# A change to a kernel

A Trainium2 kernel in Tile for eight cores. Each change is traced through the code before it is run; then its result is given, and at the end why.

## The inputs

From the reference program:

~~~python
D_MODEL = 1024
BATCH = 1
SEQ = 1024
DEPTH = 1
CHUNK = 64
N_MIXERS = 3
RMS_EPS = 1e-6
POOL_WINDOWS = (2, 4, 8, 16)
POOL_GROUPS = 4
POOL_GROUP_DIM = D_MODEL // POOL_GROUPS
GDN_HEADS = 8
GDN_HEAD_DIM = D_MODEL // GDN_HEADS
GDN_CONV = 4
FOX_HEADS = 8
FOX_HEAD_DIM = D_MODEL // FOX_HEADS
FOX_BLOCK = 128
MOE_GROUPS = 4
MOE_EXPERTS_PER_GROUP = 4
MOE_EXPERTS = MOE_GROUPS * MOE_EXPERTS_PER_GROUP
MOE_TOP_K = 2
MOE_D_FF = D_MODEL // 2
kernel_name = "hybrid_pool_gdn_fox_hmoe"
~~~

The reference program's inputs, by name, type and shape, before any split over the cores:

~~~text
x: bfloat16 [1, 1024, 1024]
norm_mix_g: bfloat16 [1, 1024]
norm_ffn_g: bfloat16 [1, 1024]
pool_w_in: bfloat16 [1, 1024, 1024]
pool_w_grp: bfloat16 [1, 4, 256, 256]
pool_scale: bfloat16 [1, 1024]
gdn_w_in: bfloat16 [0, 1024, 4112]
gdn_conv_w: bfloat16 [0, 4, 3072]
gdn_a_log: bfloat16 [0, 8]
gdn_dt_bias: bfloat16 [0, 8]
gdn_norm_g: bfloat16 [0, 128]
gdn_w_out: bfloat16 [0, 1024, 1024]
fox_w_in: bfloat16 [0, 1024, 4104]
fox_b_f: bfloat16 [0, 8]
fox_q_norm_g: bfloat16 [0, 128]
fox_k_norm_g: bfloat16 [0, 128]
fox_w_out: bfloat16 [0, 1024, 1024]
moe_w_group: bfloat16 [1, 1024, 4]
moe_b_group: bfloat16 [1, 4]
moe_w_router: bfloat16 [1, 1024, 16]
moe_b_router: bfloat16 [1, 16]
moe_w_gate: bfloat16 [1, 16, 1024, 512]
moe_w_up: bfloat16 [1, 16, 1024, 512]
moe_w_down: bfloat16 [1, 16, 512, 1024]
~~~

## The kernel

This version passes the check below.

~~~python
import ml_dtypes
import numpy as np
from contextlib import ExitStack
import concourse.bass as bass
import concourse.tile as tile
from concourse import mybir
from concourse.masks import make_identity
from concourse.replica_groups import CoreAddress, get_dma_mask_from_physical, logical_to_physical_core_id
F32 = mybir.dt.float32
BF16 = mybir.dt.bfloat16
U32 = mybir.dt.uint32
I32 = mybir.dt.int32
ACT = mybir.ActivationFunctionType
ALU = mybir.AluOpType
AX = mybir.AxisListType
ENG = mybir.EngineType
CAP = 32
QCOL = ((0, 256), (256, 512), (512, 768), (768, 1024))
NQ = len(QCOL)
EPS = 1e-6
WINDOWS = (2, 4, 8, 16)
def input_shard_spec():
    ax = ("core_a", "core_b", "hbm")
    return {
        "moe_w_gate": (None, ax, None, None),
        "moe_w_up": (None, ax, None, None),
        "moe_w_down": (None, ax, None, None),
    }
BW = 128 + 16 + 16
def pool_tables():
    t = np.zeros((2, 128, 4, BW), np.float64)
    for v in range(2):
        for g, w in enumerate(WINDOWS):
            for i in range(128):
                n = min(i + 1, w) if v == 0 else w
                for r in range(max(0, i - w + 1), i + 1):
                    t[v, r, g, i] += 1.0 / n
                t[v, i, g, i] -= 1.0
            if v:
                for row in range(128):
                    for i in range(16):
                        if row % 16 - 16 > i - w:
                            t[v, row, g, 128 + i] = 1.0 / w
    b = t.astype(ml_dtypes.bfloat16)
    b[:, :, :, 144:160] = (t[:, :, :, 0:16] - b[:, :, :, 0:16].astype(np.float64)).astype(ml_dtypes.bfloat16)
    return b.reshape(2, 128, 4 * BW)
def kernel(tc, ins, outs):
    nc = tc.nc
    V, S, G, T, SP = nc.vector, nc.scalar, nc.gpsimd, nc.tensor, nc.sync
    x, out = ins["x"], outs[0]
    out2 = out[0] if len(out.shape) == 3 else out
    with ExitStack() as es:
        cst = es.enter_context(tc.sbuf_pool(name="cst", bufs=1))
        wrk = es.enter_context(tc.sbuf_pool(name="wrk", bufs=2))
        psp = es.enter_context(tc.psum_pool(name="psp", bufs=3))
        psx = es.enter_context(tc.psum_pool(name="psx", bufs=1))
        def sb(shape, dt, name):
            return cst.tile(shape, dt, name=name)
        def ps(shape, dt=F32):
            return psp.tile(shape, dt, name="ps", tag="ps")
        pas = [psx.tile([128, 2, 8, CAP], F32, name=f"pa{i}") for i in range(2)]
        pr = psx.tile([128, 20], F32, name="pr")
        pcs = [psx.tile([128, 512], F32, name=f"pc{i}") for i in range(2)]
        es.enter_context(tc.manual_schedule())
        xs = sb([128, 1024], BF16, "xs")
        xh = sb([16, 1024], BF16, "xh")
        win = [sb([128, 8, 256], BF16, f"win{g}") for g in range(4)]
        wgrp = sb([128, 4, 2, 256], BF16, "wgrp")
        win_v = ins["pool_w_in"][0].rearrange("(p k) c -> p k c", k=8)
        bt = sb([128, 4, BW], BF16, "bt")
        bt_d = nc.inline_tensor(pool_tables(), name="pool_tab")
        g1u = sb([128, 8], BF16, "g1u")
        scb = sb([128, 1024], BF16, "scb")
        vec = sb([128, 2, 8], BF16, "vec")
        wra = sb([128, 8, 4], BF16, "wra")
        wrb = sb([128, 8, 16], BF16, "wrb")
        bias = sb([128, 20], BF16, "bias")
        wg = [sb([128, 8, 512], BF16, f"wg{j}") for j in range(2)]
        wu = [sb([128, 8, 512], BF16, f"wu{j}") for j in range(2)]
        wd = [sb([128, 4, 1024], BF16, f"wd{j}") for j in range(2)]
        def load_win(g, k0=0, k1=8, eng=SP):
            eng.dma_start(out=win[g][:, k0:k1], in_=win_v[:, k0:k1, g * 256:(g + 1) * 256])
        def load_up(t, nm, j, eng):
            return eng.dma_start(out=t[:].rearrange("p (g e) c -> p g (e c)", g=4),
                                 in_=ins[nm][0, j].rearrange("(g p e) c -> p g (e c)", g=4, p=128))
        def load_dn(j, eng):
            return eng.dma_start(out=wd[j][:], in_=ins["moe_w_down"][0, j].rearrange("(f p) c -> p f c", p=128))
        gpe = "(g p e) -> p g e"
        S.dma_start(out=g1u[:], in_=ins["norm_mix_g"][0].rearrange("(p k) -> p k", k=8))
        S.dma_start(out=vec[:, 0].rearrange("p (g e) -> p g e", g=4), in_=ins["norm_ffn_g"][0].rearrange(gpe, g=4, p=128))
        pid = SP.partition_id()
        SP.dma_start(out=xs[:], in_=x[0, bass.ds(pid * 128, 128), :])
        SP.dma_start(out=xh[:], in_=x[0, bass.ds(((pid + 7) % 8) * 128 + 112, 16), :])
        load_win(3, 0, 4)
        load_win(3, 4, 8)
        load_win(1)
        SP.dma_start(out=bt[:].rearrange("p g c -> p (g c)"), in_=bt_d[bass.ds((pid + 7) // 8, 1)].rearrange("v p c -> (v p) c"))
        SP.dma_start(out=wgrp[:], in_=ins["pool_w_grp"][0].rearrange("g (p e) c -> p g e c", e=2))
        load_win(2)
        SP.dma_start(out=scb[:], in_=ins["pool_scale"][:, :].broadcast_to([128, 1024]))
        load_win(0)
        load_up(wg[0], "moe_w_gate", 0, SP)
        load_up(wu[0], "moe_w_up", 0, SP)
        load_dn(0, SP)
        onesb = sb([128, 128], BF16, "onesb")
        V.memset(onesb[:], 1.0)
        wtile = sb([128, 512], BF16, "wtile")
        V.memset(wtile[:], 0.0)
        epst = sb([128, 1], F32, "epst")
        V.memset(epst[:], EPS)
        onef = sb([16, 128], F32, "onef")
        V.memset(onef[:], 1.0)
        for t in pas:
            V.memset(t[:], 0.0)
        warm = sb([128, 2], F32, "warm")
        S.activation(out=warm[:, 0:1], in_=epst[:], func=ACT.Sqrt)
        def dummy(n):
            for _ in range(n):
                pw = ps([128, 512])
                T.matmul(pw[:], lhsT=wtile[:, 0:128], rhs=wtile[:], start=True, stop=True)
        dummy(7)
        G.dma_start(out=wra[:].rearrange("p (g e) c -> p g (e c)", g=4), in_=ins["moe_w_group"][0].rearrange("(g p e) c -> p g (e c)", g=4, p=128))
        G.dma_start(out=wrb[:].rearrange("p (g e) c -> p g (e c)", g=4), in_=ins["moe_w_router"][0].rearrange("(g p e) c -> p g (e c)", g=4, p=128))
        G.dma_start(out=vec[:, 1].rearrange("p (g e) -> p g e", g=4), in_=ins["pool_scale"][0].rearrange(gpe, g=4, p=128))
        idb = sb([128, 128], BF16, "idb")
        G.affine_select(out=idb[:], in_=onesb[:], pattern=[[1, 128]], compare_op=ALU.is_equal,
                        fill=0.0, base=0, channel_multiplier=-1)
        rep = sb([16, 8, 16], F32, "rep")
        G.affine_select(out=rep[:], in_=onef[:].rearrange("p (a b) -> p a b", a=8), pattern=[[0, 8], [1, 16]],
                        compare_op=ALU.is_equal, fill=0.0, base=0, channel_multiplier=-1)
        G.dma_start(out=bias[:, 0:4], in_=ins["moe_b_group"][0:1, :].broadcast_to([128, 4]))
        G.dma_start(out=bias[:, 4:20], in_=ins["moe_b_router"][0:1, :].broadcast_to([128, 16]))
        upt = sb([128, 128], BF16, "upt")
        G.affine_select(out=upt[:], in_=onesb[:], pattern=[[1, 128]], compare_op=ALU.is_gt,
                        fill=0.0, base=0, channel_multiplier=-1)
        io16 = sb([128, 16], F32, "io16")
        G.iota(io16[:], pattern=[[1, 16]], base=0, channel_multiplier=0, allow_small_or_imprecise_dtypes=True)
        iosl = sb([128, CAP], BF16, "iosl")
        G.iota(iosl[:], pattern=[[1, CAP]], base=-128, channel_multiplier=0, allow_small_or_imprecise_dtypes=True)
        L8 = sb([128, 8], F32, "L8")
        V.memset(L8[:], -3.0e38)
        xr = [sb([128, 8, 8, CAP], BF16, f"xr{j}") for j in range(2)]
        yr0 = [sb([128, 2, 512], BF16, f"yr0{b}") for b in range(2)]
        yr1 = [sb([128, 2, c1 - c0], BF16, f"yr1{q}") for q, (c0, c1) in enumerate(QCOL)]
        og = [sb([128, 8, c1 - c0], BF16, f"og{q}") for q, (c0, c1) in enumerate(QCOL)]
        cr = sb([16, 8, 2], F32, "cr")
        ca = sb([16, 8, 16], F32, "ca")
        g1f = sb([128, 8], F32, "g1f")
        V.tensor_copy(g1f[:], g1u[:])
        pm = [ps([128, 4, 128], BF16) for _ in range(2)]
        for k in range(8):
            T.transpose(pm[k // 4][:, k % 4, :], xs[:, k::8], idb[:])
        ph = ps([128, 8, 16], BF16)
        for k in range(8):
            T.transpose(ph[:, k, :], xh[:, k::8], idb[0:16, 0:16])
        ss = sb([128, 2], F32, "ss")
        junk = sb([128, 1024], BF16, "junk")
        S.activation(out=junk[:], in_=xs[:], func=ACT.Square, accum_out=ss[:, 0:1])
        xhi = [sb([128, 4, 128], BF16, f"xhi{i}") for i in range(2)]
        xlo = [sb([128, 4, 128], BF16, f"xlo{i}") for i in range(2)]
        xgh = sb([128, 8, 16], F32, "xgh")
        xhl = sb([128, 8, 32], BF16, "xhl")
        rs1 = sb([128, 2], F32, "rs1")
        xg = sb([128, 4, 128], F32, "xg")
        g1b = [g1f[:, 4 * i:4 * i + 4].unsqueeze(2).broadcast_to([128, 4, 128]) for i in range(2)]
        V.tensor_tensor(out=xhi[0][:], in0=pm[0][:], in1=g1b[0], op=ALU.mult)
        V.tensor_tensor(out=xg[:], in0=pm[1][:], in1=g1b[1], op=ALU.mult)
        V.tensor_tensor(out=xgh[:], in0=ph[:], in1=g1f[:].unsqueeze(2).broadcast_to([128, 8, 16]), op=ALU.mult)
        S.copy(xhi[1][:], xg[:])
        S.copy(xhl[:, :, 0:16], xgh[:])
        for k in range(4):
            V.scalar_tensor_tensor(out=xlo[0][:, k], in0=pm[0][:, k], scalar=g1f[:, k:k + 1], in1=xhi[0][:, k],
                                   op0=ALU.mult, op1=ALU.subtract)
        G.tensor_tensor(out=xlo[1][:], in0=xg[:], in1=xhi[1][:], op=ALU.subtract)
        V.tensor_tensor(out=xhl[:, :, 16:32], in0=xgh[:], in1=xhl[:, :, 0:16], op=ALU.subtract)
        S.activation(out=rs1[:, 0:1], in_=ss[:, 0:1], func=ACT.Sqrt, bias=epst[:], scale=1.0 / 1024)
        V.reciprocal(out=rs1[:, 0:1], in_=rs1[:, 0:1])
        S.activation(out=junk[0:16], in_=xh[:], func=ACT.Square, accum_out=ss[0:16, 1:2])
        prs = ps([128, 1])
        xT = sb([128, 8, 128], BF16, "xT")
        def rstd_halo():
            T.matmul(prs[:], lhsT=rep[:].rearrange("p a b -> p (a b)"), rhs=ss[0:16, 1:2], start=True, stop=True)
            S.activation(out=rs1[:, 1:2], in_=prs[:], func=ACT.Sqrt, bias=epst[:], scale=1.0 / 1024)
            V.reciprocal(out=rs1[:, 1:2], in_=rs1[:, 1:2])
        uh = sb([128, 4, 256], BF16, "uh")
        ul = sb([128, 4, 256], BF16, "ul")
        hh = sb([128, 4, 256], BF16, "hh")
        hl = sb([128, 4, 256], BF16, "hl")
        zh = sb([128, 4, 2, 128], BF16, "zh")
        zl = sb([128, 4, 2, 128], BF16, "zl")
        ssq = sb([128, 4], F32, "ssq")
        wgs = sb([128, 4, 2, 256], BF16, "wgs")
        def u_mm(g):
            pu = pas[(3, 1, 2, 0).index(g) % 2][:].rearrange("p i r c -> p (i r c)")[:, 0:256]
            pv = ps([128, 256])
            def own():
                for k in range(8):
                    T.matmul(pu, lhsT=xhi[k // 4][:, k % 4], rhs=win[g][:, k], start=(k == 0), stop=False)
                for k in range(8):
                    T.matmul(pu, lhsT=xlo[k // 4][:, k % 4], rhs=win[g][:, k], start=False, stop=(k == 7))
            def halo():
                for s in range(2):
                    for j in range(4):
                        T.matmul(pv[32 * j:32 * j + 32], lhsT=xhl[:, 4 * s + j], rhs=win[g][:, 4 * s + j],
                                 start=(s == 0), stop=(s == 1))
            def ev(i, p, a, b):
                S.activation(out=a[:, g], in_=p, func=ACT.Copy, scale=rs1[:, i:i + 1])
                V.scalar_tensor_tensor(out=b[:, g], in0=p, scalar=rs1[:, i:i + 1], in1=a[:, g],
                                       op0=ALU.mult, op1=ALU.subtract)
            if g == 3:
                own()
                halo()
                ev(0, pu, uh, ul)
                rstd_halo()
                ev(1, pv[:], hh, hl)
            else:
                halo()
                own()
                ev(1, pv[:], hh, hl)
                ev(0, pu, uh, ul)
        def z_mm(g):
            pz = ps([128, 2, 128])
            for ct in range(2):
                T.matmul(pz[:, ct], lhsT=uh[:, g, ct::2], rhs=bt[:, g, 0:128], start=True, stop=False)
                T.matmul(pz[:, ct, 0:16], lhsT=hh[:, g, ct::2], rhs=bt[:, g, 128:144], start=False, stop=False)
                T.matmul(pz[:, ct, 0:16], lhsT=hl[:, g, ct::2], rhs=bt[:, g, 128:144], start=False, stop=False)
                if g:
                    T.matmul(pz[:, ct, 0:16], lhsT=uh[:, g, ct::2], rhs=bt[:, g, 144:160], start=False, stop=False)
                T.matmul(pz[:, ct], lhsT=ul[:, g, ct::2], rhs=bt[:, g, 0:128], start=False, stop=True)
            S.copy(zh[:, g], pz[:])
            V.tensor_tensor(out=zl[:, g], in0=pz[:], in1=zh[:, g], op=ALU.subtract)
        def y_mm(g):
            c = slice(g * 256, (g + 1) * 256)
            py = pcs[g // 2][:, g % 2 * 256:g % 2 * 256 + 256]
            T.matmul(py, lhsT=idb[:], rhs=xs[:, c], start=True, stop=False)
            for ct in range(2):
                T.matmul(py, lhsT=zh[:, g, ct, :], rhs=wgs[:, g, ct, :], start=False, stop=(ct == 1))
            for ct in range(2):
                T.matmul(pr[:], lhsT=zh[:, g, ct, :], rhs=qh[:, g, ct, :], start=False, stop=False)
                T.matmul(pr[:], lhsT=zh[:, g, ct, :], rhs=ql[:, g, ct, :], start=False, stop=False)
                T.matmul(pr[:], lhsT=zl[:, g, ct, :], rhs=qh[:, g, ct, :], start=False, stop=(g == 0 and ct == 1))
            S.activation(out=junk[:, c], in_=py, func=ACT.Square, accum_out=ssq[:, g:g + 1])
        vf = sb([128, 2, 8], F32, "vf")
        wf = sb([128, 2, 8, 20], F32, "wf")
        wh = sb([128, 2, 8, 20], BF16, "wh")
        wl = sb([128, 2, 8, 20], BF16, "wl")
        wgT = sb([128, 4, 2, 2, 128], BF16, "wgT")
        qh = sb([128, 4, 2, 20], BF16, "qh")
        ql = sb([128, 4, 2, 20], BF16, "ql")
        def pool_prep():
            G.tensor_copy(vf[:], vec[:])
            G.tensor_tensor(out=vf[:, 1, :], in0=vf[:, 0, :], in1=vf[:, 1, :], op=ALU.mult)
            for i in (1, 0):
                vb = vf[:, i, :].unsqueeze(2)
                G.tensor_tensor(out=wf[:, i, :, 0:4], in0=wra[:], in1=vb.broadcast_to([128, 8, 4]), op=ALU.mult)
                G.tensor_tensor(out=wf[:, i, :, 4:20], in0=wrb[:], in1=vb.broadcast_to([128, 8, 16]), op=ALU.mult)
                G.tensor_copy(wh[:, i], wf[:, i])
                G.tensor_tensor(out=wl[:, i], in0=wf[:, i], in1=wh[:, i], op=ALU.subtract)
            for g in (3, 1, 2, 0):
                G.tensor_tensor(out=wgs[:, g], in0=wgrp[:, g],
                                in1=scb[:, g * 256:(g + 1) * 256].unsqueeze(1).broadcast_to([128, 2, 256]), op=ALU.mult)
        def q_tr(b):
            pt = ps([128, 2, 2, 2, 128], BF16)
            for i in range(2):
                for et in range(2):
                    for ct in range(2):
                        T.transpose(pt[:, i, et, ct, :], wgrp[:, 2 * b + i, ct, et::2], idb[:])
            if b:
                S.copy(wgT[:, 2 * b:2 * b + 2], pt[:])
            else:
                V.tensor_copy(wgT[:, 2 * b:2 * b + 2], pt[:])
        def q_mm():
            pq = ps([128, 4, 2, 20])
            for g in range(4):
                for ct in range(2):
                    for et in range(2):
                        for w in (wh, wl):
                            T.matmul(pq[:, g, ct, :], lhsT=wgT[:, g, et, ct, :], rhs=w[:, 1, 2 * g + et, :],
                                     start=(et == 0 and w is wh), stop=(et == 1 and w is wl))
            V.tensor_copy(qh[:], pq[:])
            V.tensor_tensor(out=ql[:], in0=pq[:], in1=qh[:], op=ALU.subtract)
        def x_tr():
            px = ps([128, 8, 128], BF16)
            for k in range(8):
                T.transpose(px[:, k, :], xs[:, k // 2 * 256 + k % 2:k // 2 * 256 + 256:2], idb[:])
            V.tensor_copy(xT[:], px[:])
        def prx():
            for k in range(8):
                T.matmul(pr[:], lhsT=xT[:, k], rhs=wh[:, 0, k, :], start=(k == 0), stop=False)
                T.matmul(pr[:], lhsT=xT[:, k], rhs=wl[:, 0, k, :], start=False, stop=False)
        u_mm(3)
        u_mm(1)
        pool_prep()
        z_mm(3)
        q_tr(1)
        q_tr(0)
        u_mm(2)
        x_tr()
        z_mm(1)
        q_mm()
        prx()
        y_mm(3)
        u_mm(0)
        z_mm(2)
        y_mm(1)
        z_mm(0)
        y_mm(2)
        y_mm(0)
        ec = es.enter_context(ExitStack())
        cc = ec.enter_context(tc.collective(
            replica_groups=[list(range(8))],
            shared_outs=[t[:] for t in (*xr, *yr0, *yr1, *og, cr, ca)],
            sems=6 + 2 + 2 * NQ))
        sems = cc.sems
        SB, SY, SG = 6, 8, 8 + NQ
        st = sb([128, 16], F32, "st")
        V.reduce_sum(out=st[:, 0:1], in_=ssq[:, 1:4], axis=AX.X)
        V.tensor_scalar(out=st[:, 1:2], in0=st[:, 0:1], scalar1=1.0 / 1024, scalar2=EPS, op0=ALU.mult, op1=ALU.add)
        rms = sb([128, 1], F32, "rms")
        rs2 = sb([128, 1], F32, "rs2")
        S.activation(out=rms[:], in_=ssq[:, 0:1], func=ACT.Sqrt, bias=st[:, 1:2], scale=1.0 / 1024)
        dummy(6)
        V.scalar_tensor_tensor(out=L8[:, 0:4], in0=bias[:, 0:4], scalar=rms[:], in1=pr[:, 0:4], op0=ALU.mult, op1=ALU.add)
        L16 = sb([128, 16], F32, "L16")
        V.scalar_tensor_tensor(out=L16[:], in0=bias[:, 4:20], scalar=rms[:], in1=pr[:, 4:20], op0=ALU.mult, op1=ALU.add)
        V.reciprocal(out=rs2[:], in_=rms[:])
        hn = sb([128, 1024], BF16, "hn")
        for b in range(2):
            S.activation(out=hn[:, b * 512:(b + 1) * 512], in_=pcs[b][:], func=ACT.Copy, scale=rs2[:])
        gm = sb([128, 8], F32, "gm")
        gi = sb([128, 8], U32, "gi")
        V.max(out=gm[:], in_=L8[:])
        V.max_index(out=gi[:], in_max=gm[:], in_values=L8[:])
        ne = sb([128, 4], F32, "ne")
        V.tensor_tensor(out=ne[:], in0=gi[:, 0:1].broadcast_to([128, 4]), in1=io16[:, 0:4], op=ALU.not_equal)
        el = sb([128, 16], F32, "el")
        V.scalar_tensor_tensor(out=el[:].rearrange("p (a b) -> p a b", a=4), in0=ne[:].unsqueeze(2).broadcast_to([128, 4, 4]),
                               scalar=-1.0e30, in1=L16[:].rearrange("p (a b) -> p a b", a=4), op0=ALU.mult, op1=ALU.add)
        em = sb([128, 8], F32, "em")
        ei = sb([128, 8], U32, "ei")
        V.max(out=em[:], in_=el[:])
        V.max_index(out=ei[:], in_max=em[:], in_values=el[:])
        oh = sb([128, 2, 16], F32, "oh")
        V.tensor_tensor(out=oh[:], in0=ei[:, 0:2].unsqueeze(2).broadcast_to([128, 2, 16]),
                        in1=io16[:].unsqueeze(1).broadcast_to([128, 2, 16]), op=ALU.is_equal)
        sel = sb([128, 16], BF16, "sel")
        V.tensor_tensor(out=sel[:], in0=oh[:, 0], in1=oh[:, 1], op=ALU.add)
        pp = ps([128, 32])
        T.matmul(pp[:, 0:16], lhsT=upt[:], rhs=sel[:], start=True, stop=True)
        T.matmul(pp[:, 16:32], lhsT=onesb[:], rhs=sel[:], start=True, stop=True)
        posm = sb([128, 16], BF16, "posm")
        V.scalar_tensor_tensor(out=posm[:], in0=sel[:], scalar=-128.0, in1=pp[:, 0:16], op0=ALU.mult, op1=ALU.add)
        S1 = sb([128, 2, 8, CAP], BF16, "S1")
        pv = posm[:].rearrange("p (s j) -> p j s", j=2)
        for j in range(2):
            V.tensor_tensor(out=S1[:, j], in0=pv[:, j].unsqueeze(2).broadcast_to([128, 8, CAP]),
                            in1=iosl[:].unsqueeze(1).broadcast_to([128, 8, CAP]), op=ALU.is_equal)
        cs = sb([16, 8, 2], F32, "cs")
        V.tensor_scalar(out=cs[:].rearrange("p s j -> p (s j)"), in0=pp[0:16, 16:32], scalar1=float(CAP), scalar2=1.0,
                        op0=ALU.min, op1=ALU.max)
        cc.remote_dma_broadcast_einops(cr[:], cs[:], remote_sem=sems[4], rearrange="R p S f -> S p R f")
        ds_ = [sb([128, 8, 8, CAP], BF16, f"ds{j}") for j in range(2)]
        g2f = vf[:, 0, :]
        ci = sb([1, 2, 8], I32, "ci")
        one8 = sb([1, 8], F32, "one8")
        V.memset(one8[:], 1.0)
        def widths():
            cc.wait_inc(sems[4], 16, acquire=[cr[:]])
            for j in range(2):
                V.tensor_tensor_scan(out=ci[:, j], data0=one8[:], data1=cr[0:1, :, j], initial=0.0, op0=ALU.mult, op1=ALU.add)
        for j in range(2):
            for a in range(4):
                pd = pas[a // 2] if a % 2 else ps([128, 2, 8, CAP])
                for e in range(2):
                    T.matmul(pd[:, e], lhsT=hn[:, a * 256 + e:(a + 1) * 256:2], rhs=S1[:, j], start=True, stop=True)
                k = 2 * a
                if a % 2 == 0:
                    V.tensor_tensor(out=ds_[j][:, :, k:k + 2, :].rearrange("p s e c -> p e s c"), in0=pd[:],
                                    in1=g2f[:, k:k + 2].unsqueeze(2).unsqueeze(3).broadcast_to([128, 2, 8, CAP]), op=ALU.mult)
                else:
                    for e in range(2):
                        ev = S.activation(out=ds_[j][:, :, k + e, :], in_=pd[:, e], func=ACT.Copy, scale=g2f[:, k + e:k + e + 1])
                if j == 1 and a == 3:
                    gate_ins = ev
                if j == 1 and a == 1:
                    widths()
                if a % 2:
                    kk = slice(2 * a - 2, 2 * a + 2)
                    cc.remote_dma_broadcast_einops(xr[j][:, :, kk, :].rearrange("p r k c -> p r (k c)"),
                                                   ds_[j][:, :, kk, :].rearrange("p s k c -> p s (k c)"),
                                                   remote_sem=sems[2 * j + a // 2], rearrange="R p S f -> S p R f")
        for j in range(2):
            for a in range(2):
                cc.wait_inc(sems[2 * j + a], 16, acquire=[xr[j][:, :, 4 * a:4 * a + 4, :]])
        cf = sb([16, 16], F32, "cf")
        V.tensor_copy(cf[:], pp[0:16, 16:32])
        cc.remote_dma_broadcast_einops(ca[:], cf[:], remote_sem=sems[5], repeat="R p f -> S p R f")
        cc.wait_inc(sems[5], 16, acquire=[ca[:]])
        h32 = sb([128, 1024], F32, "h32")
        for b in range(2):
            V.tensor_copy(h32[:, b * 512:(b + 1) * 512], pcs[b][:])
        c1 = T.alloc_register("c1")
        T.reg_mov(c1, 1)
        packed = [T.shape_register(j) for j in range(2)]
        def set_width(j):
            n = T.alloc_register(f"n{j}")
            T.reg_load(n, ci[0:1, j, 7:8])
            T.move_shape([packed[j]], [[(c1, n), (c1, c1), (c1, c1), (c1, c1)]])
        xc = [sb([128, 8, 8 * CAP], BF16, f"xc{j}") for j in range(2)]
        offs = []
        def load_offs(eng):
            _, o = nc.values_load_multi_w_load_instructions(ci[:, :, 0:7], engines=[eng], min_val=0, max_val=7 * CAP)
            offs[:] = [[0, *o[7 * j:7 * j + 7]] for j in range(2)]
        def pack(j):
            for r in range(8):
                V.tensor_copy(xc[j][:, :, bass.ds(offs[j][r], CAP)], xr[j][:, r])
        set_width(0)
        load_offs(ENG.DVE)
        dummy(3)
        for d in (load_up(wg[1], "moe_w_gate", 1, SP), load_up(wu[1], "moe_w_up", 1, SP), load_dn(1, SP)):
            tc.add_manual_dep(d.ins, gate_ins.ins.name, mybir.DependencyInfo(
                mybir.DependencyClass.Sync, mybir.DependencyReason.DATA), reason="dispatch goes first")
        econ = sb([128, 5], F32, "econ")
        G.memset(econ[:], float(np.e))
        gx = sb([128, 5], F32, "gx")
        ge = sb([128, 5], F32, "ge")
        G.tensor_scalar(out=gx[:, 0:4], in0=L8[:, 0:4], scalar1=gm[:, 0:1], scalar2=rs2[:], op0=ALU.subtract, op1=ALU.mult)
        G.tensor_scalar(out=gx[:, 4:5], in0=em[:, 1:2], scalar1=em[:, 0:1], scalar2=rs2[:], op0=ALU.subtract, op1=ALU.mult)
        G.tensor_tensor(out=ge[:], in0=econ[:], in1=gx[:], op=ALU.pow)
        S.activation(out=warm[:, 1:2], in_=rs2[:], func=ACT.Silu)
        V.reduce_sum(out=st[:, 4:5], in_=ge[:, 0:4], axis=AX.X)
        V.tensor_scalar(out=st[:, 6:7], in0=ge[:, 4:5], scalar1=1.0, scalar2=st[:, 4:5], op0=ALU.add, op1=ALU.mult)
        V.reciprocal(out=st[:, 7:8], in_=st[:, 6:7])
        V.tensor_scalar(out=st[:, 8:9], in0=st[:, 7:8], scalar1=ge[:, 4:5], scalar2=None, op0=ALU.mult)
        gt = sb([128, 16], F32, "gt")
        V.tensor_scalar(out=gt[:], in0=oh[:, 0], scalar1=st[:, 7:8], scalar2=None, op0=ALU.mult)
        V.scalar_tensor_tensor(out=gt[:], in0=oh[:, 1], scalar=st[:, 8:9], in1=gt[:], op0=ALU.mult, op1=ALU.add)
        Gm = sb([128, 2, 2, 8, 16], BF16, "Gm")
        gtv = gt[:].rearrange("p (s j) -> p j s", j=2)
        for j in range(2):
            for h in range(2):
                G.tensor_tensor(out=Gm[:, j, h], in0=S1[:, j, :, 16 * h:16 * h + 16],
                                in1=gtv[:, j].unsqueeze(2).broadcast_to([128, 8, 16]), op=ALU.mult)
        GT = sb([128, 4, 128], BF16, "GT")
        hh_ = [sb([128, 4, 2, 8, 16], BF16, f"hx{j}") for j in range(2)]
        def gate_up(j, f, full=False):
            fc = slice(f * 128, (f + 1) * 128)
            pa = pas[f % 2]
            for i, wt in enumerate((wg[j], wu[j])):
                for k in range(8):
                    po, xi = pa[:, i], xr[j][:, :, k, :]
                    if not full:
                        po = po.rearrange("p r c -> p (r c)").shape_from_register(packed[j])
                        xi = xc[j][:, k].shape_from_register(packed[j])
                    T.matmul(po, lhsT=wt[:, k, fc], rhs=xi, start=(k == 0), stop=(k == 7))
            sl = wrk.tile([128, 8, CAP], F32, name="sl")
            S.activation(out=sl[:], in_=pa[:, 0], func=ACT.Silu)
            if full:
                V.tensor_tensor(out=hh_[j][:, f].rearrange("p h r c -> p r h c"),
                                in0=sl[:].rearrange("p r (h c) -> p r h c", h=2),
                                in1=pa[:, 1].rearrange("p r (h c) -> p r h c", h=2), op=ALU.mult)
                return
            for r in range(8):
                o = bass.ds(offs[j][r], CAP)
                V.tensor_tensor(out=hh_[j][:, f, :, r, :],
                                in0=sl[:].rearrange("p r c -> p (r c)")[:, o].rearrange("p (h c) -> p h c", h=2),
                                in1=pa[:, 1].rearrange("p r c -> p (r c)")[:, o].rearrange("p (h c) -> p h c", h=2), op=ALU.mult)
        ys0 = [sb([128, 2, 512], BF16, f"ys0{b}") for b in range(2)]
        ys1 = [sb([128, 2, c1 - c0], BF16, f"ys1{q}") for q, (c0, c1) in enumerate(QCOL)]
        os_ = [sb([128, c1 - c0], BF16, f"os{q}") for q, (c0, c1) in enumerate(QCOL)]
        out_v = out2.rearrange("(r p) c -> p r c", p=128)
        def give_back(cc, src, dst, sem):
            cc.remote_dma_broadcast_einops(dst[:].rearrange("p a c -> p (a c)"), src[:].rearrange("p a c -> p (a c)"),
                                           remote_sem=sem, rearrange="R (S a) f -> S (R a) f")
            cc.wait_inc(sem, 16, acquire=[dst[:]])
        def down0(b, cc, sem):
            for h in range(2):
                py = ps([128, 512])
                for f in range(4):
                    T.matmul(py[:], lhsT=hh_[0][:, f, h].rearrange("p r c -> p (r c)"), rhs=wd[0][:, f, b * 512:(b + 1) * 512],
                             start=(f == 0), stop=(f == 3))
                if h == 0:
                    V.tensor_copy(ys0[b][:, h, :], py[:])
                else:
                    S.copy(ys0[b][:, h, :], py[:])
            give_back(cc, ys0[b], yr0[b], sem)
        def combine0(b):
            pb = ps([128, 512])
            for h in range(2):
                T.matmul(pb[:], lhsT=GT[:, h, :], rhs=yr0[b][:, h, :], start=(h == 0), stop=(h == 1))
            V.tensor_tensor(out=h32[:, b * 512:(b + 1) * 512], in0=pb[:], in1=h32[:, b * 512:(b + 1) * 512], op=ALU.add)
        def down1(q):
            c0, c1 = QCOL[q]
            for h in range(2):
                py = ps([128, c1 - c0])
                for f in range(4):
                    T.matmul(py[:], lhsT=hh_[1][:, f, h].rearrange("p r c -> p (r c)"), rhs=wd[1][:, f, c0:c1],
                             start=(f == 0), stop=(f == 3))
                if h == 0:
                    V.tensor_copy(ys1[q][:, h, :], py[:])
                else:
                    S.copy(ys1[q][:, h, :], py[:])
        def combine1(q, dst=None):
            c0, c1 = QCOL[q]
            pf = ps([128, c1 - c0])
            for h in range(2):
                T.matmul(pf[:], lhsT=GT[:, 2 + h, :], rhs=yr1[q][:, h, :], start=(h == 0), stop=(h == 1))
            V.tensor_tensor(out=os_[q][:] if dst is None else dst[:, c0:c1], in0=pf[:], in1=h32[:, c0:c1], op=ALU.add)
        def gather(qs, own):
            for arm in tc.SwitchCoreId([ENG.Pool, ENG.SP], n=128):
                me = arm.logical % 8
                base = arm.logical - me
                phys = [logical_to_physical_core_id(base + r, 0) for r in range(8)]
                masks = [get_dma_mask_from_physical(phys[r], phys[0]) for r in range(8)]
                a0 = CoreAddress.from_physical(phys[0])
                for q in qs:
                    c0, c1 = QCOL[q]
                    so = sems[SG + q]
                    if me == 0:
                        cc.wait_inc(so, sum(bin(m).count("1") for m in masks[1:]), acquire=[og[q][:]])
                        for o in own.pop(q, ()):
                            SP.dma_start(out=out_v[:, 0, QCOL[o][0]:QCOL[o][1]], in_=os_[o][:])
                        SP.dma_start(out=out_v[:, 1:8, c0:c1], in_=og[q][:, 1:8, :])
                    else:
                        cc.remote_dma(og[q][:, me, :], os_[q][:], remote_sem=so, pid=a0.pnc, routing_id=a0.rid,
                                      dma_engine_mask=masks[me])
        pack(0)
        pack(1)
        for f in range(4):
            gate_up(0, f)
        pg = ps([128, 4, 128], BF16)
        for j in range(2):
            for h in range(2):
                T.transpose(pg[:, 2 * j + h, :], Gm[:, j, h].rearrange("p s c -> p (s c)"), idb[:])
        V.tensor_copy(GT[:], pg[:])
        set_width(1)
        down0(0, cc, sems[SB])
        down0(1, cc, sems[SB + 1])
        for f in range(4):
            gate_up(1, f)
        for b in range(2):
            combine0(b)
        cm = sb([1, 1], I32, "cm")
        V.tensor_reduce(out=cm[:], in_=ca[0:1].rearrange("p r e -> p (r e)"), axis=AX.X, op=ALU.max)
        def back1(q):
            give_back(cc, ys1[q], yr1[q], sems[SY + q])
        for q in range(NQ):
            down1(q)
            if q < NQ - 1:
                back1(q)
        most = nc.values_load(cm[:], min_val=0, max_val=128)
        combine1(0)
        combine1(1)
        gather([0], {0: [0, 1]})
        back1(NQ - 1)
        for q in range(2, NQ):
            combine1(q)
        gather(range(1, NQ), {1: [2], 3: [3]})
        ec.close()
        groups = [list(range(8))]
        def slots(r):
            for j in range(2):
                V.scalar_tensor_tensor(out=S1[:, j], in0=pv[:, j].unsqueeze(2).broadcast_to([128, 8, CAP]), scalar=float(-CAP * r),
                                       in1=iosl[:].unsqueeze(1).broadcast_to([128, 8, CAP]), op0=ALU.add, op1=ALU.is_equal)
                for h in range(2):
                    V.tensor_tensor(out=Gm[:, j, h], in0=S1[:, j, :, 16 * h:16 * h + 16],
                                    in1=gtv[:, j].unsqueeze(2).broadcast_to([128, 8, 16]), op=ALU.mult)
            pg = ps([128, 4, 128], BF16)
            for j in range(2):
                for h in range(2):
                    T.transpose(pg[:, 2 * j + h, :], Gm[:, j, h].rearrange("p s c -> p (s c)"), idb[:])
            V.tensor_copy(GT[:], pg[:])
        def more(r):
            slots(r)
            for j in range(2):
                for k in range(8):
                    pd = ps([128, 8, CAP])
                    T.matmul(pd[:], lhsT=hn[:, k // 2 * 256 + k % 2:k // 2 * 256 + 256:2], rhs=S1[:, j], start=True, stop=True)
                    V.tensor_scalar(out=ds_[j][:, :, k, :], in0=pd[:], scalar1=g2f[:, k:k + 1], scalar2=None, op0=ALU.mult)
            with tc.collective(replica_groups=groups, shared_outs=[t[:] for t in (*xr, *yr0, *yr1)], sems=3 + NQ) as c2:
                for j in range(2):
                    c2.remote_dma_broadcast_einops(xr[j][:].rearrange("p r k c -> p r (k c)"),
                                                   ds_[j][:].rearrange("p s k c -> p s (k c)"),
                                                   remote_sem=c2.sems[0], rearrange="R p S f -> S p R f")
                c2.wait_inc(c2.sems[0], 32, acquire=[t[:] for t in xr])
                for j in range(2):
                    for f in range(4):
                        gate_up(j, f, full=True)
                for b in range(2):
                    down0(b, c2, c2.sems[1 + b])
                for q in range(NQ):
                    down1(q)
                    give_back(c2, ys1[q], yr1[q], c2.sems[3 + q])
                for b in range(2):
                    combine0(b)
                for q in range(NQ):
                    combine1(q, h32)
        with tc.If(most > CAP):
            for q in range(NQ):
                combine1(q, h32)
            for r in range(1, 128 // CAP):
                more(r)
            for q, (c0, c1) in enumerate(QCOL):
                V.tensor_copy(os_[q][:], h32[:, c0:c1])
            with tc.collective(replica_groups=groups, shared_outs=[t[:] for t in og], sems=NQ) as c3:
                for q, (c0, c1) in enumerate(QCOL):
                    c3.remote_dma_broadcast_einops(og[q][:], os_[q][:], remote_sem=c3.sems[q], repeat="R p f -> S p R f")
                for q, (c0, c1) in enumerate(QCOL):
                    c3.wait_inc(c3.sems[q], 16, acquire=[og[q][:]])
                    SP.dma_start(out=out_v[:, :, c0:c1], in_=og[q][:])
~~~

## The check

Each version is built for the chip and then run in the instruction-level simulator with its race detector on. The run must end, and the outputs must be finite and agree with the reference within bounds. A version can fail by a data race, a semaphore race, a deadlock, NaN or inf, wrong values, a read of memory that it has not written, or a refusal by the build. The simulator fills memory that was never written with NaN and refuses most reads of bytes that still belong to an earlier tile. Tile gives a tile its slot at its first write; tiles of one tag take their slots in the order in which the code first writes them, while other ready work may be reordered; a deadlock over slots is found when the kernel is built.

## Change 1, to the kernel above

~~~diff
--- before.py
+++ after.py
@@ -361,13 +361,14 @@
         cc.remote_dma_broadcast_einops(cr[:], cs[:], remote_sem=sems[4], rearrange="R p S f -> S p R f")
         ds_ = [sb([128, 8, 8, CAP], BF16, f"ds{j}") for j in range(2)]
         g2f = vf[:, 0, :]
-        ci = sb([1, 2, 8], I32, "ci")
+        ci = sb([1, 3, 8], I32, "ci")
         one8 = sb([1, 8], F32, "one8")
         V.memset(one8[:], 1.0)
         def widths():
             cc.wait_inc(sems[4], 16, acquire=[cr[:]])
             for j in range(2):
                 V.tensor_tensor_scan(out=ci[:, j], data0=one8[:], data1=cr[0:1, :, j], initial=0.0, op0=ALU.mult, op1=ALU.add)
+            V.tensor_reduce(out=ci[:, 2, 7:8], in_=cr[0:1, :, 0], axis=AX.X, op=ALU.max)
         for j in range(2):
             for a in range(4):
                 pd = pas[a // 2] if a % 2 else ps([128, 2, 8, CAP])
@@ -398,43 +399,56 @@
         cc.wait_inc(sems[5], 16, acquire=[ca[:]])
         h32 = sb([128, 1024], F32, "h32")
         for b in range(2):
-            V.tensor_copy(h32[:, b * 512:(b + 1) * 512], pcs[b][:])
-        c1 = T.alloc_register("c1")
-        T.reg_mov(c1, 1)
-        packed = [T.shape_register(j) for j in range(2)]
-        def set_width(j):
-            n = T.alloc_register(f"n{j}")
-            T.reg_load(n, ci[0:1, j, 7:8])
-            T.move_shape([packed[j]], [[(c1, n), (c1, c1), (c1, c1), (c1, c1)]])
+            S.copy(h32[:, b * 512:(b + 1) * 512], pcs[b][:])
+        spk = [T.shape_register(j) for j in range(2)]
+        sin, sout = T.shape_register(2), T.shape_register(3)
+        def set_widths():
+            _, (n0, n1, w0) = nc.values_load_multi_w_load_instructions(
+                ci[:, :, 7], engines=[ENG.PE], min_val=1, max_val=8 * CAP,
+                skip_runtime_bounds_check_because="counts clipped to 1..CAP and the sums of 8 of them")
+            reg = T.alloc_register
+            k1, k8, kc, ki = reg("k1"), reg("k8"), reg("kc"), reg("ki")
+            for r, v in ((k1, 1), (k8, 8), (kc, CAP), (ki, 8 * CAP)):
+                T.reg_mov(r, v)
+            e = (k1, k1)
+            T.move_shape([*spk, sin, sout], [[(k1, n0), e, e, e], [(k1, n1), e, e, e],
+                                             [(k1, w0), (ki, k8), e, e], [(k1, w0), (kc, k8), e, e]])
         xc = [sb([128, 8, 8 * CAP], BF16, f"xc{j}") for j in range(2)]
+        hc = [sb([128, 4, 8 * CAP], BF16, f"hc{j}") for j in range(2)]
         offs = []
         def load_offs(eng):
-            _, o = nc.values_load_multi_w_load_instructions(ci[:, :, 0:7], engines=[eng], min_val=0, max_val=7 * CAP)
+            _, o = nc.values_load_multi_w_load_instructions(ci[:, :, 0:7], engines=[eng], min_val=0, max_val=7 * CAP,
+                skip_runtime_bounds_check_because="sums of at most 7 counts, each clipped to 1..CAP")
             offs[:] = [[0, *o[7 * j:7 * j + 7]] for j in range(2)]
         def pack(j):
             for r in range(8):
                 V.tensor_copy(xc[j][:, :, bass.ds(offs[j][r], CAP)], xr[j][:, r])
-        set_width(0)
+        set_widths()
         load_offs(ENG.DVE)
+        pack(0)
         dummy(3)
         for d in (load_up(wg[1], "moe_w_gate", 1, SP), load_up(wu[1], "moe_w_up", 1, SP), load_dn(1, SP)):
             tc.add_manual_dep(d.ins, gate_ins.ins.name, mybir.DependencyInfo(
                 mybir.DependencyClass.Sync, mybir.DependencyReason.DATA), reason="dispatch goes first")
         econ = sb([128, 5], F32, "econ")
         G.memset(econ[:], float(np.e))
+        neg1 = sb([128, 1], F32, "neg1")
+        G.memset(neg1[:], -1.0)
         gx = sb([128, 5], F32, "gx")
         ge = sb([128, 5], F32, "ge")
         G.tensor_scalar(out=gx[:, 0:4], in0=L8[:, 0:4], scalar1=gm[:, 0:1], scalar2=rs2[:], op0=ALU.subtract, op1=ALU.mult)
         G.tensor_scalar(out=gx[:, 4:5], in0=em[:, 1:2], scalar1=em[:, 0:1], scalar2=rs2[:], op0=ALU.subtract, op1=ALU.mult)
         G.tensor_tensor(out=ge[:], in0=econ[:], in1=gx[:], op=ALU.pow)
         S.activation(out=warm[:, 1:2], in_=rs2[:], func=ACT.Silu)
-        V.reduce_sum(out=st[:, 4:5], in_=ge[:, 0:4], axis=AX.X)
-        V.tensor_scalar(out=st[:, 6:7], in0=ge[:, 4:5], scalar1=1.0, scalar2=st[:, 4:5], op0=ALU.add, op1=ALU.mult)
-        V.reciprocal(out=st[:, 7:8], in_=st[:, 6:7])
-        V.tensor_scalar(out=st[:, 8:9], in0=st[:, 7:8], scalar1=ge[:, 4:5], scalar2=None, op0=ALU.mult)
+        G.tensor_tensor(out=st[:, 4:6], in0=ge[:, 0:2], in1=ge[:, 2:4], op=ALU.add)
+        G.tensor_tensor(out=st[:, 6:7], in0=st[:, 4:5], in1=st[:, 5:6], op=ALU.add)
+        G.tensor_scalar(out=st[:, 7:8], in0=ge[:, 4:5], scalar1=1.0, scalar2=st[:, 6:7], op0=ALU.add, op1=ALU.mult)
         gt = sb([128, 16], F32, "gt")
-        V.tensor_scalar(out=gt[:], in0=oh[:, 0], scalar1=st[:, 7:8], scalar2=None, op0=ALU.mult)
-        V.scalar_tensor_tensor(out=gt[:], in0=oh[:, 1], scalar=st[:, 8:9], in1=gt[:], op0=ALU.mult, op1=ALU.add)
+        gt2 = sb([128, 16], F32, "gt2")
+        G.tensor_scalar(out=gt2[:], in0=oh[:, 1], scalar1=ge[:, 4:5], scalar2=None, op0=ALU.mult)
+        G.tensor_tensor(out=gt2[:], in0=gt2[:], in1=oh[:, 0], op=ALU.add)
+        G.tensor_tensor(out=st[:, 8:9], in0=st[:, 7:8], in1=neg1[:], op=ALU.pow)
+        G.tensor_scalar(out=gt[:], in0=gt2[:], scalar1=st[:, 8:9], scalar2=None, op0=ALU.mult)
         Gm = sb([128, 2, 2, 8, 16], BF16, "Gm")
         gtv = gt[:].rearrange("p (s j) -> p j s", j=2)
         for j in range(2):
@@ -443,28 +457,31 @@
                                 in1=gtv[:, j].unsqueeze(2).broadcast_to([128, 8, 16]), op=ALU.mult)
         GT = sb([128, 4, 128], BF16, "GT")
         hh_ = [sb([128, 4, 2, 8, 16], BF16, f"hx{j}") for j in range(2)]
-        def gate_up(j, f, full=False):
+        def gate_up(j, f, how):
             fc = slice(f * 128, (f + 1) * 128)
             pa = pas[f % 2]
             for i, wt in enumerate((wg[j], wu[j])):
                 for k in range(8):
                     po, xi = pa[:, i], xr[j][:, :, k, :]
-                    if not full:
-                        po = po.rearrange("p r c -> p (r c)").shape_from_register(packed[j])
-                        xi = xc[j][:, k].shape_from_register(packed[j])
+                    if how == "packed":
+                        po = po.rearrange("p r c -> p (r c)").shape_from_register(spk[j])
+                        xi = xc[j][:, k].shape_from_register(spk[j])
+                    elif how == "widest":
+                        po, xi = po.shape_from_register(sout), xi.shape_from_register(sin)
                     T.matmul(po, lhsT=wt[:, k, fc], rhs=xi, start=(k == 0), stop=(k == 7))
             sl = wrk.tile([128, 8, CAP], F32, name="sl")
             S.activation(out=sl[:], in_=pa[:, 0], func=ACT.Silu)
-            if full:
+            if how == "packed":
+                V.tensor_tensor(out=hc[j][:, f], in0=sl[:].rearrange("p r c -> p (r c)"),
+                                in1=pa[:, 1].rearrange("p r c -> p (r c)"), op=ALU.mult)
+            else:
                 V.tensor_tensor(out=hh_[j][:, f].rearrange("p h r c -> p r h c"),
                                 in0=sl[:].rearrange("p r (h c) -> p r h c", h=2),
                                 in1=pa[:, 1].rearrange("p r (h c) -> p r h c", h=2), op=ALU.mult)
-                return
+        def unpack(j, f0, f1):
             for r in range(8):
-                o = bass.ds(offs[j][r], CAP)
-                V.tensor_tensor(out=hh_[j][:, f, :, r, :],
-                                in0=sl[:].rearrange("p r c -> p (r c)")[:, o].rearrange("p (h c) -> p h c", h=2),
-                                in1=pa[:, 1].rearrange("p r c -> p (r c)")[:, o].rearrange("p (h c) -> p h c", h=2), op=ALU.mult)
+                V.tensor_copy(hh_[j][:, f0:f1, :, r, :],
+                              hc[j][:, f0:f1, bass.ds(offs[j][r], CAP)].rearrange("p f (h c) -> p f h c", h=2))
         ys0 = [sb([128, 2, 512], BF16, f"ys0{b}") for b in range(2)]
         ys1 = [sb([128, 2, c1 - c0], BF16, f"ys1{q}") for q, (c0, c1) in enumerate(QCOL)]
         os_ = [sb([128, c1 - c0], BF16, f"os{q}") for q, (c0, c1) in enumerate(QCOL)]
@@ -524,20 +541,22 @@
                     else:
                         cc.remote_dma(og[q][:, me, :], os_[q][:], remote_sem=so, pid=a0.pnc, routing_id=a0.rid,
                                       dma_engine_mask=masks[me])
-        pack(0)
+        gate_up(0, 0, "widest")
+        for f in range(1, 4):
+            gate_up(0, f, "packed")
+        unpack(0, 1, 4)
         pack(1)
-        for f in range(4):
-            gate_up(0, f)
         pg = ps([128, 4, 128], BF16)
         for j in range(2):
             for h in range(2):
                 T.transpose(pg[:, 2 * j + h, :], Gm[:, j, h].rearrange("p s c -> p (s c)"), idb[:])
         V.tensor_copy(GT[:], pg[:])
-        set_width(1)
+        gate_up(1, 0, "packed")
         down0(0, cc, sems[SB])
         down0(1, cc, sems[SB + 1])
-        for f in range(4):
-            gate_up(1, f)
+        for f in range(1, 4):
+            gate_up(1, f, "packed")
+        unpack(1, 0, 4)
         for b in range(2):
             combine0(b)
         cm = sb([1, 1], I32, "cm")
@@ -585,7 +604,7 @@
                 c2.wait_inc(c2.sems[0], 32, acquire=[t[:] for t in xr])
                 for j in range(2):
                     for f in range(4):
-                        gate_up(j, f, full=True)
+                        gate_up(j, f, "full")
                 for b in range(2):
                     down0(b, c2, c2.sems[1 + b])
                 for q in range(NQ):
~~~

### Trace

1. Hunks, in order.
 - `ci` grows from [1, 2, 8] to [1, 3, 8] I32. `widths()` gains a `V.tensor_reduce` into `ci[:, 2, 7:8]`.
 - The `h32` copies from `pcs` move from V to S.
 - `set_width(j)` becomes `set_widths()`, with three PE values from `ci[:, :, 7]` and four shape registers. `hc` is new. `load_offs` gains a skip argument. `pack(0)` moves up.
 - The gate arithmetic moves from V to G, with new tiles `neg1` and `gt2`.
 - `gate_up` takes `how` as "packed", "widest" or "full". `unpack` is new and copies `hc` to `hh_`.
 - The main sequence is reordered. `more` passes "full".

2. The bytes of `ci`. The scan writes `ci[:, j]` for j = 0 and 1, so flat elements 0..7 and 8..15 are written. The new reduce writes `ci[:, 2, 7:8]`, flat element 23. No other printed line writes `ci`. Elements 16..22 therefore have no writer.

3. The readers of `ci`. `set_widths` loads `ci[:, :, 7]`, elements 7, 15 and 23, all written. `load_offs` loads `ci[:, :, 0:7]`. With the old shape this was elements 0..6 and 8..14, 14 values, all written. With the new shape the first slice covers three rows: 0..6, 8..14 and 16..22, 21 values. Does anything fill 16..22 before `load_offs(ENG.DVE)`? From step 2, nothing does. The slice is passed whole to `nc.values_load_multi_w_load_instructions`, so its words are loaded into DVE registers, seven of them from memory never written.

4. Are the seven extra values harmless? `offs[:] = [[0, *o[7 * j:7 * j + 7]] for j in range(2)]` uses o[0:7] and o[7:14], so o[14:21] never reaches an address. The packed offsets are right, and no wrong value follows. The read itself remains, and the check counts a read of memory not written as a failure. `skip_runtime_bounds_check_because` removes a range test on the values; it does not write the bytes. Whether the builder drops loads whose results go unused is not shown.

5. The reduce. `cr[0:1, :, 0]` holds eight counts for local expert 0, clipped to 1..32 by the `cs` line. Max is exact in fp32. The output is [1, 1] I32, and the input is acquired by `cc.wait_inc(sems[4], 16, acquire=[cr[:]])` just before. This closes.

6. The widest shapes. `xr[0]` is [128, 8, 8, 32], so a rank step is 8 * 32 = 256 = `ki`. `pa[:, 0]` is [8, 32], rank step 32 = `kc`. With w0 = 32 the output is 256 columns; with w0 = 5 it is 40. Input and output counts agree, and the farthest output is 7 * 32 + 31 = 255. This is inside the half tile.

7. PSUM contents. Each `pas` tile is 2 * 8 * 32 * 4 = 2048 bytes, one bank. The up half's `start` clears bits in the whole bank, as the Trainium skill's PSUM page says, but not data, and the gate half has already finished accumulating. Columns beyond w0 or n hold earlier finite results of the same tile, after `V.memset(t[:], 0.0)`. The activation therefore reads written finite bytes.

8. `hc` and `unpack`. Packed trips write all 256 columns of `hc[j][:, f]`. For j = 0, f = 1, 2, 3 are packed and `unpack(0, 1, 4)` reads exactly those; f = 0 goes straight into `hh_[0][:, 0]`. For j = 1, f = 0 and then 1..3 are packed before `unpack(1, 0, 4)`. The largest offset is 7 * 32 = 224, and 224 + 32 = 256. The copy is [128, 3 or 4, 2, 16] on both sides. Slots past a rank's count carry a neighbour's finite values, which `Gm` multiplies by zero since `S1` has no one there. This closes.

9. Packing. `pack(0)` runs ranks 0..7 in order on V, so each rank's overlapping tail is overwritten by the next. It comes after `load_offs` and after the `xr` waits. `pack(1)` precedes `gate_up(1, 0, "packed")`. No cycle: V reaches `pack(1)` after the expert 0 products, which need only `xr[0]` and `xc[0]`.

10. PE and bank order. `gate_up` uses `pas[f % 2]`: 0, 1, 0, 1, then `gate_up(1, 0)` takes `pas[0]`, whose f = 2 readers are earlier in V and S order. `down0` needs all of `hh_[0]`, from the widest product and `unpack(0, 1, 4)`, both earlier on V. `sl` alternates two slots, with readers ahead of the next write. No slot cycle.

11. The gate arithmetic on G. st[4:6] = ge[0:2] + ge[2:4], st6 is their sum, st7 = (ge4 + 1) * st6 and st8 = st7 ** -1. The base is positive, and operand order matches the existing `econ ** gx`. Then gt = (oh1 * ge4 + oh0) * st8, equal to the old weights. All operands are SBUF, so the ban on GpSimd in PSUM is not met. `neg1` is memset before use.

12. The `h32` copies on S read PSUM and write fp32 SBUF, which is legal for ScalarE. The later V adds read that tile under the same name.

13. Space. The growth is `hc`, 2 * 2048 = 4096 bytes, plus under 200 bytes of small tiles. The printed tiles come to roughly 195 KB (decimal) against about 208 KiB usable, so the margin is several times the growth.

14. Weighing. The shapes, packing, unpacking, gate weights and orders close. What remains is certain on every schedule and every core: the unchanged slice `ci[:, :, 0:7]` now takes in row 2, of which only column 7 is written. The forecast is a read of never-written memory at the DVE offset loads, before any expert matmul of the new scheme matters. The doubt is that the seven values are unused, so the run would agree with the reference if such register loads were dropped or went unchecked.

Verdict before the run: it reads memory that it has not written, or goes out of bounds (chance of passing: 27 in 100).

### Result

The version read memory that it had not written, or went out of bounds.

~~~text
concourse.bass_interp.WorkerFailure: Worker process crashed during simulation: 1 (exit code 1), 2 (exit code 1), 3 (exit code 1), 4 (exit code 1), 5 (exit code 1), 6 (exit code 1), 7 (exit code 1), 8 (exit code 1)
Worker 1 raised RuntimeError: Attempt to read data for sbuf tensor ci_631 (id: 96) accessed memory that's partially uninitialized
(The other workers' errors are in this exception's `raised`, and on stderr.)
~~~

## Trying a fix

Step 3 of the trace found it: the message's `ci_631` is `ci`, now [1, 3, 8], and the unchanged slice `ci[:, :, 0:7]` in `load_offs` takes in elements 16..22, which nothing writes. Bounding the middle index to rows 0 and 1 restores the 14 offsets that `offs` uses; `set_widths` reads only written words.

~~~diff
--- before.py
+++ after.py
@@ -418,5 +418,5 @@
         offs = []
         def load_offs(eng):
-            _, o = nc.values_load_multi_w_load_instructions(ci[:, :, 0:7], engines=[eng], min_val=0, max_val=7 * CAP,
+            _, o = nc.values_load_multi_w_load_instructions(ci[:, 0:2, 0:7], engines=[eng], min_val=0, max_val=7 * CAP,
                 skip_runtime_bounds_check_because="sums of at most 7 counts, each clipped to 1..CAP")
             offs[:] = [[0, *o[7 * j:7 * j + 7]] for j in range(2)]
~~~

The load now names elements 0..6 and 8..14, all written by the two scans, and `o` has exactly the 14 values that `offs` slices. No bytes or instructions are added, and seven DVE registers fewer are asked for. The remaining risk is a fault the early stop hid: the widest shapes with their register operands, or the `pow` of minus one on G. The trace's steps 5 to 12 speak against wrong values. Chance of passing: 81 in 100.

The patched version passed the check.

The pass confirms that the unwritten words were the only fault that the check found: the widest and packed shapes and the gate arithmetic on G ran and agreed with the reference; the patched version was not run on a chip. The single hunk cures the fault by no longer reading row 2, and gives up nothing of the change. The other printed reader, `ci[:, :, 7]`, needs all three rows and stays as it is.

## Why change 1 failed

The rule comes from the check: a register load may not read memory never written, whether or not the value is used afterwards. In the kernel before the change the same bare slice covered two rows, both fully written by the scans, which protected it.

On a chip the load would likely fetch stale words harmlessly (not run): `o[7 * j:7 * j + 7]` for j = 0, 1 uses only the first 14 values.

The trace in hindsight. Step 3 decided it, and step 4 rightly saw that none of the seven extra values reaches an address. The result settles step 4's open doubt: the unused words are still read in simulation and refused.

Step 8 was wrong in one detail: slots past a rank's count carry a neighbour's values only up to the packed total. Beyond that total they hold the finite leftovers of step 7, which `Gm` multiplies by zero as well.

Step 13's growth of 4096 bytes for `hc` recounts (2 tiles of 4 * 256 * 2 bytes). Apart from that detail, steps 6 to 11 closed the shapes, packing and gate arithmetic; the patched version, which leaves those lines as they were, bears them out in simulation.

To carry over. When a change adds a row to a small tile, recheck each older slice with a bare `:` on that axis: it now covers the new row, and each word it reads needs a writer even if the loaded value is discarded.
